# A change to a kernel

A Trainium2 kernel in Tile for eight cores. Each change is traced through the code before it is run; then its result is given, and at the end why.

## The inputs

From the reference program:

~~~python
D_MODEL = 1024
BATCH = 1
SEQ = 512
DEPTH = 2
GRID_W = 64
CTX_LEN = 256
MIX_WIDTH = D_MODEL
RET_WIDTH = MIX_WIDTH // 2
RET_HEADS = 8
RET_HEAD_DIM = RET_WIDTH // RET_HEADS
FOURIER_WIDTH = MIX_WIDTH // 4
FOURIER_GROUPS = 4
CONV_WIDTH = MIX_WIDTH // 4
CONV_GROUPS = 4
CHUNK = 128
ROPE_BASE = 10000.0
FFN_HIDDEN = ((8 * D_MODEL // 3 + 127) // 128) * 128
EPS = 1e-6
Q0 = 0
K0 = Q0 + RET_WIDTH
V0 = K0 + RET_WIDTH
G0 = V0 + RET_WIDTH
F0 = G0 + RET_WIDTH
CB0 = F0 + FOURIER_WIDTH
CC0 = CB0 + CONV_WIDTH
CH0 = CC0 + CONV_WIDTH
IN_WIDTH = CH0 + CONV_WIDTH
kernel_name = 'hybrid_retention_fourier_shortconv_dit'
_drawn_inputs = setup_float32
def setup_float32(seed: int = 0) -> dict:
    key = jax.random.key(0)
    ks = jax.random.split(key, 14)
    f32 = jnp.float32
    def nrm(k, shape, scale):
        return jax.random.normal(k, shape, f32) * scale
    base = np.log(2.0 ** (5.0 + np.arange(RET_HEADS)) - 1.0).astype(np.float32)
    return {
        'x': nrm(ks[0], (BATCH, SEQ, D_MODEL), 1.0),
        'c': nrm(ks[1], (BATCH, D_MODEL), 1.0),
        'ctx': nrm(ks[2], (BATCH, CTX_LEN, D_MODEL), 1.0),
        'c_ctx': nrm(ks[3], (D_MODEL,), 1.0),
        'w_mod': nrm(ks[4], (DEPTH, D_MODEL, 6 * D_MODEL), D_MODEL ** -0.5),
        'b_mod': nrm(ks[5], (DEPTH, 6 * D_MODEL), 0.02),
        'w_in': nrm(ks[6], (DEPTH, D_MODEL, IN_WIDTH), D_MODEL ** -0.5),
        'ret_decay_logit': jnp.asarray(base) + nrm(ks[7], (DEPTH, 2, RET_HEADS), 0.1),
        'mix_conv_w': nrm(ks[8], (DEPTH, 3, CONV_WIDTH), 3 ** -0.5),
        'w_out': nrm(ks[9], (DEPTH, MIX_WIDTH, D_MODEL), MIX_WIDTH ** -0.5),
        'ffn_w_up': nrm(ks[10], (DEPTH, D_MODEL, 2 * FFN_HIDDEN), D_MODEL ** -0.5),
        'ffn_conv_w': nrm(ks[11], (DEPTH, 3, 2 * FFN_HIDDEN), 3 ** -0.5),
        'ffn_w_down': nrm(ks[12], (DEPTH, FFN_HIDDEN, D_MODEL), FFN_HIDDEN ** -0.5),
        'final_norm_g': 1.0 + nrm(ks[13], (D_MODEL,), 0.05),
    }
def setup_float32(seed=0):
    import zlib
    import numpy as np
    out = dict(_drawn_inputs(seed))
    spreads = {}
    factors = {}
    for name, (base, spread) in spreads.items():
        noise = np.random.default_rng([zlib.crc32(name.encode()), seed]).standard_normal(out[name].shape)
        drawn = base * np.exp(spread * noise) if base else spread * noise
        out[name] = __import__('jax').numpy.asarray(drawn.astype(out[name].dtype))
    for name, factor in factors.items():
        out[name] = (out[name] * factor).astype(out[name].dtype)
    return out
def setup_inputs():
    return {k: jnp.asarray(v).astype(jnp.bfloat16) for k, v in setup_float32(0).items()}
~~~

## The kernel

This version passes the check below. Parts that the changes do not touch are left out, as marked.

~~~python
import numpy as np
import ml_dtypes
import concourse.bass as bass
from concourse import mybir
F32 = mybir.dt.float32
BF = mybir.dt.bfloat16
ALU = mybir.AluOpType
ACTF = mybir.ActivationFunctionType
AXES = ("core_a", "core_b", "hbm")
GROUPS = [list(range(8))]
EPS = 1e-6
HP = 352
PS = (128, 128, 96)
def input_shard_spec():
    return {
        "c": (None, AXES),
        "c_ctx": (AXES,),
        "w_mod": (None, AXES, None),
        "ret_decay_logit": (None, None, AXES),
        "mix_conv_w": (None, None, AXES),
        "ffn_w_down": (None, AXES, None),
    }
def _bf(a):
    return np.ascontiguousarray(a.astype(ml_dtypes.bfloat16))
def _tables():
# ... lines 26 to 29 left out
    dft = np.stack([np.cos(ae), -np.sin(ae), np.cos(ao), -np.sin(ao)], axis=1)
    dft = dft.reshape(2, 128, 4, 256).transpose(1, 0, 2, 3)
# ... lines 32 to 40 left out
    cos = np.tile(np.cos(ang), (4, 1))
# ... lines 42 to 49 left out
def kernel(tc, ins, outs):
# ... lines 51 to 60 left out
    with contextlib.ExitStack() as es:
        es.enter_context(tc.manual_schedule(engines={ET.PE, ET.DVE, ET.Activation, ET.SP}))
        W = es.enter_context(tc.sbuf_pool(name="w", bufs=1))
        X = es.enter_context(tc.sbuf_pool(name="xch", bufs=1))
        T = es.enter_context(tc.sbuf_pool(name="tmp", bufs=2))
        PM = es.enter_context(tc.psum_pool(name="pm", bufs=4))
        PA = es.enter_context(tc.psum_pool(name="pa", bufs=2))
        PT = es.enter_context(tc.psum_pool(name="pt", bufs=1))
        PJ = es.enter_context(tc.psum_pool(name="pj", bufs=1))
        dma = nc.sync.dma_start
        V = nc.vector
        misc = W.tile([128, 256], BF, name="misc")
        cc_raw = W.tile([128, 2], BF, name="cc_raw")
        xnat = W.tile([128, 1024], BF, name="xnat")
        wmc = {}
        def load_wm(l, c):
            t = X.tile([128, 2048], BF, name=f"wm{l}{c}", tag="wm", bufs=3)
            if l:
                V.memset(t[0:1, 0:1], 0.0)
            dma(out=t[:], in_=ins["w_mod"][l, :, c * 2048:(c + 1) * 2048])
            wmc[l, c] = t
        brow = W.tile([96, 128], BF, name="brow")
        dl = W.tile([128, 4], BF, name="dl")
        cwrow = W.tile([6, 2, HP], BF, name="cwrow")
        grow = W.tile([8, 128], BF, name="grow")
        mcw = W.tile([128, 6], BF, name="mcw")
        rope = W.tile([128, 2, 512], BF, name="rope")
        dft = W.tile([128, 2, 4, 256], BF, name="dft")
        chd = W.tile([64, 64], BF, name="chd")
        wi = [W.tile([128, 8, 224], BF, name=f"wi{l}") for l in range(2)]
        wv = [W.tile([128, 8, 192], BF, name=f"wv{l}") for l in range(2)]
        wf = [W.tile([128, 8, 64], BF, name=f"wf{l}") for l in range(2)]
        wo = [W.tile([128, 1024], BF, name=f"wo{l}") for l in range(2)]
        wu = [W.tile([128, 8, 2, HP], BF, name=f"wu{l}") for l in range(2)]
        wd = [W.tile([128, 3, 1024], BF, name=f"wd{l}") for l in range(2)]
# ... lines 96 to 108 left out
        def load_wo(l):
            dma(out=wo[l][0:64, :], in_=ins["w_out"][l, bass.ds(pid * 64, 64), :])
            dma(out=wo[l][96:128, :], in_=ins["w_out"][l, bass.ds(pid * 32 + 512, 32), :])
            dma(out=wo[l][64:96, :], in_=ins["w_out"][l, bass.ds(pid * 32 + 768, 32), :])
        def load_up(l, k):
            src = ins["ffn_w_up"][l].rearrange("(k p) n -> p k n", p=128)
            dma(out=wu[l][:, k:k + 4, 0, :], in_=src[:, k:k + 4, bass.ds(pid * HP, HP)])
            dma(out=wu[l][:, k:k + 4, 1, :], in_=src[:, k:k + 4, bass.ds(pid * HP + 2816, HP)])
        def load_down(l):
            for k in range(3):
                dma(out=wd[l][:PS[k], k, :], in_=ins["ffn_w_down"][l, 128 * k:128 * k + PS[k], :])
# ... lines 120 to 131 left out
        perm = misc[:, 128:256]
        def ag(dst, src, pat, stream):
            with tc.collective(replica_groups=GROUPS, shared_outs=[dst], sems=1, stream=stream) as cc:
                (r,) = cc.sems
                inc = cc.remote_dma_broadcast_einops(dst, src, remote_sem=r, repeat=pat)
                cc.wait_inc(r, inc, acquire=[dst])
        def ag2(dst, src, stream):
            with tc.collective(replica_groups=GROUPS, shared_outs=[dst[:]], sems=1, stream=stream) as cc:
                (r,) = cc.sems
                inc = cc.remote_dma_broadcast_einops(dst[:], src, remote_sem=r, repeat="R (p f) c -> S (R p) f c",
                                                     sizes={"f": 2})
                cc.wait_inc(r, inc, acquire=[dst[:]])
        def a2a(dst, src, stream):
            with tc.collective(replica_groups=GROUPS, shared_outs=[dst], sems=1, stream=stream) as cc:
                (r,) = cc.sems
                inc = cc.remote_dma_broadcast_einops(dst, src, remote_sem=r, rearrange="R p S f -> S p R f")
                cc.wait_inc(r, inc, acquire=[dst])
        BN = "CAB"
        I32 = mybir.dt.int32
        C0, C1, C2 = 0.63541677, -0.04858394, 0.00166861
        SV = float(np.sqrt(C2 * 2.0 ** -64))
        QA = C1 * 2.0 ** -64 / SV
        QB = C0 * 2.0 ** -64
        pend = []
        def tick():
            if pend:
                pend.pop(0)()
        def drain():
            while pend:
                tick()
        def neg_rsqrt(src, n, rows=128):
            xe = T.tile([rows, n], F32, name="rq_x", tag=f"rq_x{n}")
            t = T.tile([rows, n], F32, name="rq_t", tag=f"rq_t{n}")
            w = T.tile([rows, n], F32, name="rq_w", tag=f"rq_w{n}")
            r = T.tile([rows, n], F32, name="rq_r", tag=f"rq_r{n}", bufs=3)
            V.tensor_scalar(out=xe[:], in0=src, scalar1=EPS, scalar2=None, op0=ALU.add)
            tick()
            V.tensor_scalar(out=t[:].bitcast(I32), in0=xe[:].bitcast(I32), scalar1=1, scalar2=-1,
                            op0=ALU.logical_shift_right, op1=ALU.bitwise_xor)
            tick()
            V.scalar_tensor_tensor(out=w[:], in0=t[:], scalar=2.0 ** -64, in1=t[:], op0=ALU.mult, op1=ALU.mult)
            tick()
            V.scalar_tensor_tensor(out=w[:], in0=w[:], scalar=SV * 2.0 ** -64, in1=xe[:], op0=ALU.mult, op1=ALU.mult)
            tick()
            V.scalar_tensor_tensor(out=w[:], in0=w[:], scalar=QA, in1=w[:], op0=ALU.add, op1=ALU.mult)
            tick()
            V.scalar_tensor_tensor(out=r[:], in0=w[:], scalar=QB, in1=t[:], op0=ALU.add, op1=ALU.mult)
            tick()
            return r
        epsb = W.tile([128, 1], F32, name="epsb")
        V.memset(epsb[:], EPS)
        def root_a(src, n, rows=128):
            r = T.tile([rows, n], F32, name="rt", tag=f"rt{n}", bufs=3)
            nc.scalar.activation(r[:], src, ACTF.Sqrt, bias=epsb[:rows])
            return r
        def root(src, n, rows=128):
            r = root_a(src, n, rows)
            V.reciprocal(r[:], r[:])
            return r
        def preload(f):
            nc.scalar.activation(dmy[:], lnb[:] if f == ACTF.Silu else epsb[:], f)
        ones = W.tile([128, 128], BF, name="ones")
        V.memset(ones[:], 1.0 / 1024)
        nid = W.tile([128, 128], F32, name="nid")
        lnb = W.tile([128, 1], F32, name="lnb")
        V.memset(lnb[:], float(np.log(0.125)))
        warm_ = W.tile([128, 512], BF, name="warm")
        V.memset(warm_[:], 0.0)
        dmy = W.tile([128, 1], F32, name="dmy")
        nc.scalar.activation(dmy[:], lnb[:], ACTF.Silu)
        cs = W.tile([128, 2], BF, name="cs")
        nc.scalar.activation(cs[:], cc_raw[:], ACTF.Silu)
        pj = PJ.tile([128, 512], F32, name="pj")
        def warm(n):
            for _ in range(n):
                nc.tensor.matmul(pj[:], lhsT=warm_[:, 0:128], rhs=warm_[:], start=True, stop=True)
        nb = W.tile([128, 96], F32, name="nb")
        mod = [W.tile([128, 48, 2], F32, name=f"mod{l}") for l in range(2)]
        mrc = {}
        def mods_send(l, t0, t1, stream):
            mods_go(l, t0, t1, stream, mods_mm(l, t0, t1))
        def mods_mm(l, t0, t1):
            n = t1 - t0
            if l:
                pm_ = PM.tile([128, n, 2], F32, name="pmod", tag="mm")
            else:
                pm_ = PT.tile([128, n, 2], F32, name="pmod", tag="pt")
            for j in range(n):
                nc.tensor.matmul(pm_[:, j, :], lhsT=wmc[l, (t0 + j) // 16][:, ((t0 + j) % 16) * 128:((t0 + j) % 16 + 1) * 128],
                                 rhs=cs[:], start=True, stop=True)
            return pm_
        def mods_go(l, t0, t1, stream, pm_):
            n = t1 - t0
            snd = X.tile([128, n * 2], F32, name=f"ms{l}_{t0}")
            rcv = X.tile([128, 8, n * 2], F32, name=f"mr{n}", tag="mr")
            V.tensor_copy(snd[:], pm_[:].rearrange("p a b -> p (a b)"))
            ag(rcv[:], snd[:], "R p f -> S p R f", stream)
            mrc[l, t0] = rcv
        def mods_recv(l, t0, t1):
            n = t1 - t0
            m = mod[l][:, t0:t1, :]
            V.tensor_reduce(out=m.rearrange("p a b -> p (a b)"), in_=mrc[l, t0][:].rearrange("p r f -> p f r"),
                            axis=mybir.AxisListType.X, op=ALU.add)
            V.tensor_tensor(out=m, in0=nb[:, l * 48 + t0:l * 48 + t1].unsqueeze(2).to_broadcast([128, n, 2]), in1=m,
                            op=ALU.subtract)
        NU = 896
        dif = X.tile([128, NU], F32, name="dif")
        nc.gpsimd.iota(dif[:], pattern=[[1, NU]], base=-384, channel_multiplier=-1,
                       allow_small_or_imprecise_dtypes=True)
        Gm = [W.tile([128, NU], BF, name=f"G{l}") for l in range(2)]
        Gc = [W.tile([128, 640], BF, name=f"Gc{l}") for l in range(2)]
        def mask_a(l):
            a = X.tile([128, NU], F32, name="ma", bufs=2)
            nc.scalar.activation(a[:], dif[:], ACTF.Copy, scale=ld[:, 2 * l:2 * l + 1])
            return a
        def mask_e(l):
            lf, nlb = ld[:, 2 * l:2 * l + 1], nl[:, 2 * l + 1:2 * l + 2]
            e1 = X.tile([128, 640], BF, name="e1")
            e2 = X.tile([128, 640], BF, name="e2")
            nc.scalar.activation(e1[:], dif[:, 0:640], ACTF.Exp, bias=eb_[:, 2 * l:2 * l + 1], scale=lf)
            nc.scalar.activation(e2[:], dif[:, 0:640], ACTF.Exp, bias=eb_[:, 2 * l + 1:2 * l + 2], scale=nlb)
            nc.gpsimd.tensor_tensor(out=Gc[l][:], in0=e1[:], in1=e2[:], op=ALU.add)
        def mask_min(l, a):
            V.scalar_tensor_tensor(out=a[:], in0=dif[:], scalar=nl[:, 2 * l + 1:2 * l + 2], in1=a[:],
                                   op0=ALU.mult, op1=ALU.min)
        def mask_fin(l, a):
            nc.scalar.activation(Gm[l][:], a[:], ACTF.Exp, bias=lnb[:])
            V.scalar_tensor_tensor(out=Gm[l][:, 384:512], in0=ident, scalar=0.125, in1=Gm[l][:, 384:512],
                                   op0=ALU.mult, op1=ALU.add)
        z = W.tile([128, 4], F32, name="dz")
        za = W.tile([128, 4], F32, name="dza")
        ld = W.tile([128, 4], F32, name="ld")
        V.tensor_scalar(out=z[:], in0=dl[:], scalar1=0.0, scalar2=None, op0=ALU.min)
        V.scalar_tensor_tensor(out=za[:], in0=z[:], scalar=2.0, in1=dl[:], op0=ALU.mult, op1=ALU.subtract)
        nl = W.tile([128, 4], F32, name="nl")
        eb_ = W.tile([128, 4], F32, name="eb_")
        def decay_scalars():
            V.tensor_tensor(out=ld[:], in0=z[:], in1=za[:], op=ALU.subtract)
            V.tensor_scalar(out=nl[:], in0=ld[:], scalar1=-1.0, scalar2=None, op0=ALU.mult)
            for l in range(2):
                V.tensor_scalar(out=eb_[:, 2 * l:2 * l + 1], in0=ld[:, 2 * l:2 * l + 1], scalar1=512.0,
                                scalar2=lnb[:], op0=ALU.mult, op1=ALU.add)
                V.tensor_scalar(out=eb_[:, 2 * l + 1:2 * l + 2], in0=ld[:, 2 * l + 1:2 * l + 2], scalar1=256.0,
                                scalar2=lnb[:], op0=ALU.mult, op1=ALU.add)
        sqn = T.tile([96, 1024], BF, name="sqn", tag="xh", bufs=2)
        msn = T.tile([96, 1], F32, name="msn", bufs=1)
# ... lines 278 to 283 left out
        xh = T.tile([96, 1024], BF, name="xh", tag="xh", bufs=2)
        V.tensor_scalar(out=xh[:], in0=xnat[0:96, :], scalar1=rn[:], scalar2=None, op0=ALU.mult)
        mods_send(0, 0, 16, "M")
        decay_scalars()
        def bt(ap):
            return ap.unsqueeze(2).to_broadcast([128, 8, 32])
        def bk(ap):
            return ap.unsqueeze(1).to_broadcast([128, 8, 32])
        ptx = PM.tile([128, 8, 96], BF, name="ptx", tag="mm")
# ... lines 293 to 295 left out
        def send_x(b):
            hs = X.tile([128, 8, 32], BF, name=f"hs{b}")
            if b == 1:
                nc.scalar.copy(hs[:], ptx[:, :, 32 * b:32 * b + 32])
            else:
                V.tensor_copy(hs[:], ptx[:, :, 32 * b:32 * b + 32])
            hb = X.tile([128, 8, 8, 32], BF, name=f"h{b}")
            ag(hb[:], hs[:], "R p a b -> S p R a b", BN[b])
            xg[b] = hb
# ... lines 305 to 310 left out
        xall = W.tile([128, 3, 8, 32], F32, name="xall")
        xr = [xall[:, b] for b in range(3)]
        xrp = {}
        def load_xr_pe():
            p = PM.tile([128, 8, 96], BF, name="ptr", tag="mm")
            for k in range(8):
                nc.tensor.transpose(p[:, k, :], xnat[0:96, k * 128:(k + 1) * 128], ident[0:96, 0:96])
            xrp[0] = p
        def load_xr_out():
            V.tensor_copy(xall[:].rearrange("p b k t -> p k b t"), xrp[0][:].rearrange("p k (b t) -> p k b t", b=3))
        pb = PT.tile([128, 96], BF, name="pb", tag="pt")
        nc.tensor.transpose(pb[:], brow[:], ident[0:96, 0:96])
        V.tensor_scalar(out=nid[:], in0=ident, scalar1=-1.0, scalar2=None, op0=ALU.mult)
        V.tensor_scalar(out=nb[:], in0=pb[:], scalar1=-1.0, scalar2=None, op0=ALU.mult)
# ... lines 325 to 331 left out
        def prep_wi_t(l):
            p1 = (PA if l else PM).tile([64, 8, 128], BF, name="pwf", tag="pa" if l else "mm")
            for k in range(8):
                nc.tensor.transpose(p1[:, k, :], wf[l][:, k, :], ident)
            return p1
        def prep_wi_a(l):
            prep_wi_c(l, prep_wi_t(l))
        def prep_wi_c(l, p1):
            wfT = T.tile([64, 8, 128], BF, name="wfT", tag="xh", bufs=2)
            V.tensor_copy(wfT[:], p1[:])
            wfT_[l] = wfT
        def prep_wi_b(l):
            p2 = PM.tile([128, 8, 64], F32, name="mm", tag="mm")
            for k in range(8):
                nc.tensor.matmul(p2[:, k, :], lhsT=wfT_[l][:, k, :], rhs=chd[:], start=True, stop=True)
            nc.scalar.copy(wv[l][:, :, 64:128], p2[:])
        hbuf = {}
        psh = W.tile([128, 8, 2], F32, name="psh")
        def modulate(b, na=0, np_=0):
            s = 0 if b > 0 else 1
            hm = X.tile([128, 8, 256], BF, name=f"hm{b}", tag=f"rc{b}")
# ... lines 353 to 362 left out
        def gate(ap, after=None):
            if after is None:
                V.memset(ap, 0.0)
            else:
                V.tensor_copy(ap, after)
        def loads0():
            gate(rope[0:1, 0, 0:1])
            dma(out=rope[:], in_=rope_d[:, :, :])
            load_wm(0, 1)
            load_wm(0, 2)
            cwsrc = ins["ffn_conv_w"].rearrange("l t c -> (l t) c")
            dma(out=cwrow[:, 0, :], in_=cwsrc[:, bass.ds(pid * HP, HP)])
            dma(out=cwrow[:, 1, :], in_=cwsrc[:, bass.ds(pid * HP + 2816, HP)])
            dma(out=dft[:], in_=dft_d[:, :, :, :])
            load_wo(0)
        def loads0_ffn():
            gate(wu[0][0:1, 0, 0, 0:1])
            load_up(0, 0)
            load_up(0, 4)
            for h in range(3):
                load_wm(1, h)
            load_wi(1, 1)
        mcwf = W.tile([128, 6], F32, name="mcwf")
        dg = W.tile([128, 6, 32], BF, name="dg")
        def prep_dg():
            nc.gpsimd.tensor_copy(mcwf[0:32, :], mcw[0:32, :])
            for j in range(6):
                nc.gpsimd.tensor_scalar(out=dg[0:32, j, :], in0=ident[0:32, 0:32], scalar1=mcwf[0:32, j:j + 1],
                                        scalar2=None, op0=ALU.mult)
        rbuf, upre = {}, {}
        racc = {}
        def red_pre(b):
            ps = PA.tile([128, 8, 32], F32, name="psum_r", tag="pa")
            nc.tensor.matmul(ps[:].rearrange("p a b -> p (a b)"), lhsT=nid[:], rhs=xr[b].rearrange("p a b -> p (a b)"),
                             start=True, stop=False)
            racc[b] = ps
        def red_sum(b):
            pre = b in racc
            ps = racc.pop(b) if pre else PA.tile([128, 8, 32], F32, name="psum_r", tag="pa")
            for r in range(8):
                nc.tensor.matmul(ps[:].rearrange("p a b -> p (a b)"), lhsT=ident, rhs=rbuf[b][:, r, :],
                                 start=(r == 0 and not pre), stop=(r == 7))
            return ps, pre
        def red(b, mod_sc):
            red_fin(b, mod_sc, red_sum(b))
        def red_fin(b, mod_sc, acc):
            s = 0 if b > 0 else 1
            ps, pre = acc
            sq = T.tile([128, 8, 32], BF, name="sq", bufs=3)
            u = T.tile([128, 8, 32], F32, name="upre", bufs=3)
# ... lines 413 to 421 left out
        def sc_of(l, which):
            o = 24 * which + 8
            return lambda s: mod[l][:, o:o + 8, s]
        def nrm(b, l, which, fill=None):
            s = 0 if b > 0 else 1
            sq, u, acc = upre[b]
            ps = PT.tile([128, 32], F32, name="pn", tag="pt")
            for k in range(8):
                nc.tensor.matmul(ps[:], lhsT=ones[:], rhs=sq[:, k, :], start=(k == 0), stop=(k == 7))
            direct = (b > 0) == (which == 1)
            rs = root(ps[:], 32) if direct else neg_rsqrt(ps[:], 32)
            if fill:
                fill()
            if acc is not None:
                nc.scalar.mul(xr[b], acc[:], -1.0)
            hs = X.tile([128, 32, 8] if which == 0 else [128, 8, 32], BF, name=f"hs{b}")
            h1 = T.tile([128, 8, 32], F32, name="h1")
            V.tensor_tensor(out=h1[:], in0=u[:], in1=bk(rs[:]), op=ALU.mult)
            nsh = bt(mod[l][:, 24 * which:24 * which + 8, s])
            hv = hs[:].rearrange("p t k -> p k t") if which == 0 else hs[:]
            if direct and acc is None:
                V.scalar_tensor_tensor(out=hv, in0=h1[:], scalar=-1.0, in1=nsh, op0=ALU.mult, op1=ALU.subtract)
            else:
                V.tensor_tensor(out=hv, in0=h1[:], in1=nsh, op=ALU.subtract)
            if which == 0:
                hb = X.tile([128, 8, 32, 8], BF, name=f"h{b}")
                hbuf[b] = hb[:].rearrange("p r t k -> p k (r t)")
            else:
                hb = X.tile([128, 8, 8, 32], BF, name=f"h{b}")
                hbuf[b] = hb[:].rearrange("p r k t -> p k r t")
            ag(hb[:], hs[:], "R p a b -> S p R a b", BN[b])
        def proj_evac(b, l, goff, snd, ps, d, on_dve):
            s = 0 if b > 0 else 1
            if on_dve:
                V.tensor_tensor(out=snd[:, :, d:d + 2, :].rearrange("p s d t -> p d s t"),
                                in0=ps[:].rearrange("p d (s t) -> p d s t", s=8),
                                in1=mod[l][:, goff + d:goff + d + 2, s].unsqueeze(2).unsqueeze(3)
                                .to_broadcast([128, 2, 8, 32]), op=ALU.mult)
            else:
                for i in range(2):
                    nc.scalar.activation(snd[:, :, d + i, :], ps[:, i, :].rearrange("p (s t) -> p s t", s=8),
                                         ACTF.Copy, scale=mod[l][:, goff + d + i, s:s + 1])
        def proj_end(b, snd):
            rc = X.tile([128, 8, 256], BF, name=f"rc{b}")
            a2a(rc[:], snd[:].rearrange("p s d t -> p s (d t)"), BN[b])
            rbuf[b] = rc
        def proj_send(b, l, goff, lhs_fn, rhs_fn, nk):
            snd = X.tile([128, 8, 8, 32], BF, name=f"sd{b}")
            pss = []
            for g, ks in enumerate([range(nk - 1), [nk - 1]]):
                for d in range(0, 8, 2):
                    if g == 0:
                        pss.append(PM.tile([128, 2, 256], F32, name="mm", tag="mm"))
# ... lines 475 to 482 left out
        NB = (256, 512)
        qT = [W.tile([64, n], BF, name=f"qT{i}") for i, n in enumerate(NB)]
        kT = W.tile([64, 768], BF, name="kT")
        vf = W.tile([128, 6, 192], BF, name="vf")
        sg = W.tile([128, 6, 64], BF, name="sg")
        ccb = W.tile([96, 768], BF, name="ccb")
        zp = [W.tile([32, n + 2], BF, name=f"zp{i}") for i, n in enumerate(NB)]
# ... lines 490 to 492 left out
        y = [W.tile([128, n], BF, name=f"y{i}") for i, n in enumerate(NB)]
        def hk(b, k):
            return hbuf[b][:, k]
        qk_ = {}
        def inproj_q(b, l, kv_only=False):
            ps = PM.tile([128, 256], F32, name="mm", tag="mm")
            for k in range(8):
                nc.tensor.matmul(ps[:], lhsT=wi[l][:, k, 0:128], rhs=hk(b, k), start=(k == 0), stop=(k == 7))
            if b == 0:
                if not kv_only:
                    nc.scalar.copy(qT[0][:, :], ps[0:64, :])
                nc.scalar.copy(kT[:, 0:256], ps[64:128, :])
                return None
            qk = T.tile([128, 256], BF, name="qk")
            nc.scalar.copy(qk[:], ps[:])
            return qk
        def inproj_a(b, l, kv_only=False, mid=None, post=None):
            c0 = 256 * b
            qk = qk_.pop(b, None) or inproj_q(b, l, kv_only)
            x0 = 256 * (b - 1)
            if mid:
                mid()
            if not kv_only:
                pc = PM.tile([96, 256], F32, name="mm", tag="mm")
                for k in range(8):
                    nc.tensor.matmul(pc[:], lhsT=wi[l][:, k, 128:224], rhs=hk(b, k), start=(k == 0), stop=(k == 7))
            if post:
                post()
            if b > 0:
                pr = PA.tile([128, 256], F32, name="prope", tag="pa")
                nc.tensor.matmul(pr[:], lhsT=perm, rhs=qk[:], start=True, stop=True)
                ra = T.tile([128, 256], BF, name="ra")
                rb = T.tile([128, 256], BF, name="rb")
                V.tensor_tensor(out=ra[:], in0=qk[:], in1=rope[:, 0, x0:x0 + 256], op=ALU.mult)
                V.tensor_tensor(out=rb[:], in0=pr[:], in1=rope[:, 1, x0:x0 + 256], op=ALU.mult)
                V.tensor_tensor(out=qT[1][:, x0:x0 + 256], in0=ra[0:64, :], in1=rb[0:64, :], op=ALU.add)
                V.tensor_tensor(out=kT[:, c0:c0 + 256], in0=ra[64:128, :], in1=rb[64:128, :], op=ALU.add)
            if not kv_only:
                nc.scalar.copy(ccb[0:32, c0:c0 + 256], pc[0:32, :])
                nc.scalar.copy(ccb[64:96, c0:c0 + 256], pc[64:96, :])
                i, z0 = (0, 0) if b == 0 else (1, 256 * (b - 1))
                V.tensor_tensor(out=zp[i][:, 1 + z0:1 + z0 + 256], in0=pc[32:64, :],
                                in1=ccb[0:32, c0:c0 + 256], op=ALU.mult)
        def inproj_b(b, l, kv_only=False, mid=None):
            nv = 64 if kv_only else 192
            pv = PM.tile([128, 2, 192], F32, name="mm", tag="mm")
            for j in range(2):
                if j and mid:
                    mid()
                for k in range(8):
                    nc.tensor.matmul(pv[:, j, 0:nv], lhsT=hbuf[b][:, k, 128 * j:128 * j + 128], rhs=wv[l][:, k, 0:nv],
                                     start=(k == 0), stop=(k == 7))
            V.tensor_copy(vf[:, 2 * b:2 * b + 2, 0:nv], pv[:, :, 0:nv])
        def inproj(b, l, kv_only=False):
            inproj_a(b, l, kv_only)
            inproj_b(b, l, kv_only)
        def gates(i):
            t0, nt = ((0, 2), (2, 4))[i]
            nc.scalar.activation(sg[:, t0:t0 + nt, :], vf[:, t0:t0 + nt, 128:192], ACTF.Silu)
        sts = {}
        def score(i, l, j, how="dve"):
            n = NB[i]
            ps = PM.tile([128, n], F32, name="mm", tag="mm")
            nc.tensor.matmul(ps[:], lhsT=kT[:, 128 * j:128 * j + 128], rhs=qT[i][:, :], start=True, stop=True)
            jt = j if i == 0 else j - 2
            if i == 1 and j < 2:
                g = Gc[l][:, 128 - 128 * j:128 - 128 * j + n]
            else:
                g = Gm[l][:, 384 - 128 * jt:384 - 128 * jt + n]
            st = T.tile([128, n], BF, name="st", tag=f"st{i}", bufs=6 if i else 2)
            if how == "dve":
                V.tensor_tensor(out=st[:], in0=ps[:], in1=g, op=ALU.mult)
            else:
                sr = T.tile([128, n], BF, name="sr", bufs=3)
                nc.scalar.copy(sr[:], ps[:])
                (nc.gpsimd if how == "pool" else V).tensor_tensor(out=st[:], in0=sr[:], in1=g, op=ALU.mult)
            sts[i, j] = st
        po_, pg_, rr_ = {}, {}, {}
        def ov(i, tiles, first, last, halves=(0, 2)):
            for t0 in halves[:NB[i] // 256]:
                if first:
                    po_[i, t0] = PA.tile([128, 2, 64], F32, name="po", tag="pa")
                po = po_[i, t0]
                for jj, j in enumerate(tiles):
                    for t in range(2):
                        nc.tensor.matmul(po[:, t, :], lhsT=sts[i, j][:, 128 * (t0 + t):128 * (t0 + t) + 128],
                                         rhs=vf[:, j, 0:64], start=(first and jj == 0 and t == 0),
                                         stop=(last and jj == len(tiles) - 1 and t == 1))
        def head_sq(i, t0):
            osq = T.tile([128, 2, 64], F32, name="osq")
            nc.scalar.activation(osq[:], po_[i, t0][:], ACTF.Square, scale=0.125)
            ms = T.tile([128, 2], F32, name="ms", bufs=3)
            V.tensor_reduce(out=ms[:], in_=osq[:], axis=mybir.AxisListType.X, op=ALU.add)
            return ms
        def head_mul(i, t0, rr):
            g0 = t0 if i == 0 else t0 + 2
            pg = T.tile([128, 2, 64], BF, name="pg")
            V.tensor_tensor(out=pg[:], in0=po_[i, t0][:], in1=sg[:, g0:g0 + 2, :], op=ALU.mult)
            V.reciprocal(rr[:], rr[:])
            yn = T.tile([128, 2, 64], BF, name="yn", bufs=3)
            for t in range(2):
                V.tensor_scalar(out=yn[:, t, :], in0=pg[:, t, :], scalar1=rr[:, t:t + 1], scalar2=None, op0=ALU.mult)
            rr_[i, t0] = yn
        def head_norm(i, t0=0):
            ms = head_sq(i, t0)
            head_mul(i, t0, root_a(ms[:], 2))
        def head_out(i, t0=0):
            py = PM.tile([64, 2, 128], BF, name="mm", tag="mm")
            for t in range(2):
                nc.tensor.transpose(py[:, t, :], rr_[i, t0][:, t, :], ident)
            nc.scalar.mul(y[i][0:64, 128 * t0:128 * t0 + 256], py[:].rearrange("p a b -> p (a b)"), 1.0)
        def mconv(i, l):
            n = NB[i]
            c0 = 0 if i == 0 else 256
            pc = PM.tile([128, n], F32, name="mm", tag="mm")
            for t in range(3):
                nc.tensor.matmul(pc[64:96, :], lhsT=dg[0:32, 3 * l + t, :], rhs=zp[i][:, t:t + n],
                                 start=(t == 0), stop=(t == 2), tile_position=(0, 64))
            return pc
        def mconv_out(i, pc):
            n = NB[i]
            c0 = 0 if i == 0 else 256
            V.tensor_tensor(out=y[i][64:96, :], in0=pc[64:96, :], in1=ccb[64:96, c0:c0 + n], op=ALU.mult)
        fs_ = {}
        def four_prep():
            fs = T.tile([128, 2, 2, 64], BF, name="fs", bufs=1)
            V.tensor_tensor(out=fs[:, 0], in0=vf[:, 2:4, 64:128], in1=vf[:, 4:6, 64:128], op=ALU.add)
            V.tensor_tensor(out=fs[:, 1], in0=vf[:, 2:4, 64:128], in1=vf[:, 4:6, 64:128], op=ALU.subtract)
            fs_[0] = fs
        def four(i):
            if i == 0:
                pf = PT.tile([128, 256], F32, name="pf", tag="pt")
                for k in range(4):
                    kt, cs_ = divmod(k, 2)
                    nc.tensor.matmul(pf[96:128, :], lhsT=vf[:, kt, 64 + 32 * cs_:96 + 32 * cs_], rhs=dft[:, kt, cs_, :],
                                     start=(k == 0), stop=(k == 3), tile_position=(0, 96))
                nc.scalar.mul(y[0][96:128, :], pf[96:128, :], 1.0 / 16)
            else:
                fs = fs_[0]
                pf = PT.tile([128, 2, 256], F32, name="pf", tag="pt")
                for eo in range(2):
                    for k in range(4):
                        kt, cs_ = divmod(k, 2)
                        nc.tensor.matmul(pf[96:128, eo, :], lhsT=fs[:, eo, kt, 32 * cs_:32 * cs_ + 32],
                                         rhs=dft[:, kt, 2 * eo + cs_, :], start=(k == 0), stop=(k == 3),
                                         tile_position=(0, 96))
                fs_[1] = pf
        def four_out():
            nc.scalar.mul(y[1][96:128, :].rearrange("p (s e) -> p e s", e=2), fs_[1][96:128, :, :], 512.0 ** -0.5)
        wsnd = {}
        def wout(b, l, ds=(0, 2, 4, 6), engs=(0, 1, 0, 1)):
            i, z0 = (0, 0) if b == 0 else (1, 256 * (b - 1))
            if ds[0] == 0:
                wsnd[b] = X.tile([128, 8, 8, 32], BF, name=f"sd{b}")
            for d, e in zip(ds, engs):
                ps = PM.tile([128, 2, 256], F32, name="mm", tag="mm")
                for j in range(2):
                    nc.tensor.matmul(ps[:, j, :], lhsT=wo[l][:, (d + j) * 128:(d + j) * 128 + 128],
                                     rhs=y[i][:, z0:z0 + 256], start=True, stop=True)
                proj_evac(b, l, 16, wsnd[b], ps, d, e)
            if ds[-1] == 6:
                proj_end(b, wsnd[b])
        def finish_mix(l, tiles, first):
            ov(1, tiles, first, True, (0,))
            head_norm(1)
            four_out()
            pc = mconv(1, l)
            ov(1, tiles, first, True, (2,))
            mconv_out(1, pc)
            ms = head_sq(1, 2)
            warm(1)
            head_out(1)
            rt = root_a(ms[:], 2)
            head_mul(1, 2, rt)
            warm(1)
            wout(1, l)
            red_pre(1)
            head_out(1, 2)
            if l == 0:
                score(0, 0, 0)
                score(0, 0, 1)
                four(0)
            else:
                warm(1)
            wout(2, l)
            if l == 0:
                mconv_out(0, mconv(0, 0))
        cw = W.tile([128, 3, 2, 6], F32, name="cw")
        dcv = W.tile([128, 2, 3, 3, 128], BF, name="dcv")
        def prep_dcv(l):
            for p in range(1 if l else 0, 3):
                for t in range(3):
                    V.tensor_scalar(out=dcv[:PS[p], l, p, t, 0:PS[p]], in0=ident[:PS[p], :PS[p]],
                                    scalar1=cw[:PS[p], p, 1, 3 * l + t:3 * l + t + 1], scalar2=None, op0=ALU.mult)
        def prep_cw():
            pc = PT.tile([128, 3, 2, 6], BF, name="pcw", tag="pt")
            for k in range(3):
                for v in range(2):
                    nc.tensor.transpose(pc[:PS[k], k, v, :], cwrow[:, v, 128 * k:128 * k + PS[k]], ident[0:6, 0:6])
            V.tensor_copy(cw[:, 0:2], pc[:, 0:2])
            V.tensor_copy(cw[:96, 2], pc[:96, 2])
        ub = [W.tile([128, 3, 2, n + 2], BF, name=f"ub{i}") for i, n in enumerate(NB)]
        for i, n in enumerate(NB):
            nc.gpsimd.memset(ub[i][:, :, :, 0:1], 0.0)
            nc.gpsimd.memset(ub[i][:, :, :, n + 1:n + 2], 0.0)
        aT = [W.tile([128, 3, n], BF, name=f"aT{i}") for i, n in enumerate(NB)]
        def up(b, l, p, mid=None):
            i, z0 = (0, 0) if b == 0 else (1, 256 * (b - 1))
            m = PS[p]
            ps = PM.tile([128, 2, 256], F32, name="mm", tag="mm")
            for v in range(2):
                if v and mid:
                    mid()
                for k in range(8):
                    nc.tensor.matmul(ps[:m, v, :], lhsT=wu[l][:, k, v, 128 * p:128 * p + m], rhs=hk(b, k),
                                     start=(k == 0), stop=(k == 7))
            nc.scalar.copy(ub[i][:m, p, :, 1 + z0:1 + z0 + 256], ps[:m])
        cvs = {}
        def fconv_mid(b, l, p, on_pe):
            i = 0 if b == 0 else 1
            t0, t1 = ((0, 256), (0, 255), (255, 512))[b]
            m = PS[p]
            cv = T.tile([128, 2, 258], BF, name="cv", bufs=3)
            for v in ((0,) if on_pe else (1, 0)):
                nc.scalar.activation(cv[:m, v, 0:t1 - t0], ub[i][:m, p, v, t0 + 1:t1 + 1], ACTF.Copy,
                                     scale=cw[:m, p, v, 3 * l + 1:3 * l + 2])
            cvs[b, p] = (cv, on_pe)
        def fconv(b, l, p):
# ... lines 721 to 725 left out
            sl = T.tile([128, 258], BF, name="sl")
            if on_pe:
                pg = PA.tile([128, 257], F32, name="pgc", tag="pa")
# ... lines 729 to 731 left out
            def tap(t, v):
                V.scalar_tensor_tensor(out=cv[:m, v, 0:n], in0=ub[i][:m, p, v, t0 + t:t1 + t],
                                       scalar=cw[:m, p, v, 3 * l + t:3 * l + t + 1], in1=cv[:m, v, 0:n],
                                       op0=ALU.mult, op1=ALU.add)
            def fin():
                nc.scalar.activation(sl[:m, 0:n], pg[:m, 0:n] if on_pe else cv[:m, 1, 0:n], ACTF.Silu)
                V.tensor_tensor(out=aT[i][:m, p, t0:t1], in0=cv[:m, 0, 0:n], in1=sl[:m, 0:n], op=ALU.mult)
            return [lambda t=t, v=v: tap(t, v) for v in ((0,) if on_pe else (1, 0)) for t in (0, 2)] + [fin]
        def fconv_all(b, l, p):
            for f in fconv(b, l, p):
                f()
        def down(b, l):
            i, z0 = (0, 0) if b == 0 else (1, 256 * (b - 1))
            proj_send(b, l, 40, lambda k, d: wd[l][:PS[k], k, d * 128:d * 128 + 128],
                      lambda k: aT[i][:PS[k], k, z0:z0 + 256], 3)
        mods_recv(0, 0, 16)
        V.tensor_scalar(out=psh[:], in0=mod[0][:, 0:8, :], scalar1=-1.0, scalar2=None, op0=ALU.mult)
        load_xr_pe()
        load_xr_out()
        warm(5)
        modulate(0, 2)
        loads0()
        modulate(1, 2)
        inproj_a(0, 0, post=lambda: prep_wi_a(0))
        modulate(2, 3)
        inproj_a(1, 0, mid=lambda: prep_wi_b(0))
        a1 = mask_a(1)
        mask_e(1)
# ... lines 760 to 769 left out
        inproj_b(2, 0)
        preload(ACTF.Silu)
        four_prep()
        score(1, 0, 2, "pool")
        score(1, 0, 3)
        score(1, 0, 4, "pool")
        score(1, 0, 5)
        score(1, 0, 0, "act")
        score(1, 0, 1)
        mods_recv(0, 16, 48)
        gates(1)
        gates(0)
        preload(ACTF.Sqrt)
        four(1)
        finish_mix(0, (2, 3, 5, 1, 0, 4), True)
        red(1, sc_of(0, 1))
        ov(0, (0, 1), True, True)
        ctx = {}
        def fill_mix():
            ctx["ms"] = head_sq(0, 0)
            ctx["rr"] = root_a(ctx["ms"][:], 2)
        nrm(1, 0, 1, fill_mix)
        gate(wv[1][0:1, 0, 0:1])
        load_wi(1, 2)
        gate(wd[0][0:1, 0, 0:1])
        load_down(0)
        head_mul(0, 0, ctx["rr"])
        warm(3)
        pmod1 = mods_mm(1, 0, 48)
        mods_go(1, 0, 48, "M", pmod1)
        prep_cw()
        head_out(0)
        acc2 = red_sum(2)
        wout(0, 0, engs=(1, 0, 1, 0))
        red_fin(2, sc_of(0, 1), acc2)
        def ffn_chain(units, l, pe_units, hooks=None):
            prev = None
            for n_, u in enumerate(units):
                up(u[0], l, u[1])
                fconv_mid(u[0], l, u[1], u in pe_units)
# ... lines 810 to 815 left out
            def last():
                fconv_all(prev[0], l, prev[1])
            return last
        def loads1_c():
            gate(wu[1][0:1, 0, 0, 0:1], ub[1][0:1, 0, 0, 1:2])
            load_up(1, 0)
            load_up(1, 4)
        def loads1_b():
            gate(wi[1][0:1, 0, 0:1])
            load_wi(1, 0)
            load_wo(1)
        def loads1_d():
            gate(wd[1][0:1, 0, 0:1])
            load_down(1)
            dma(out=grow[:], in_=ins["final_norm_g"].rearrange("(t c) -> t c", c=128))
        AB = [(b, p) for b in (1, 2) for p in range(3)]
        last = ffn_chain(AB + [(0, 0)], 0, ((1, 2), (2, 1), (2, 2)), {
            0: (lambda: mods_recv(1, 0, 48), lambda: prep_dcv(0), lambda: nrm(2, 0, 1), lambda: preload(ACTF.Silu),
                lambda: prep_wi_a(1)),
            1: (loads1_c, lambda: red(0, sc_of(0, 1)), lambda: prep_wi_b(1)),
            2: (lambda: nrm(0, 0, 1),), 3: (loads1_b,), 4: (loads1_d,)})
        down(1, 0)
        last()
        down(2, 0)
        red(1, sc_of(1, 0))
        up(0, 0, 1, lambda: nrm(1, 1, 0))
        fconv_mid(0, 0, 1, True)
        red(2, sc_of(1, 0))
        pend.extend(fconv(0, 0, 1))
        up(0, 0, 2, lambda: nrm(2, 1, 0))
        drain()
        fconv_mid(0, 0, 2, True)
        qk_[1] = inproj_q(1, 1)
        fconv_all(0, 0, 2)
        preload(ACTF.Sqrt)
        down(0, 0)
        prep_dcv(1)
        inproj_a(1, 1)
        inproj_b(1, 1)
        red(0, sc_of(1, 0))
        inproj_a(2, 1, mid=lambda: (nrm(0, 1, 0), preload(ACTF.Silu)))
        inproj_b(2, 1)
        four_prep()
        score(1, 1, 2, "pool")
        score(1, 1, 4)
        score(1, 1, 3, "pool")
        score(1, 1, 5)
        gates(1)
        preload(ACTF.Sqrt)
        inproj_a(0, 1, kv_only=True)
        inproj_b(0, 1, kv_only=True)
        score(1, 1, 0)
        score(1, 1, 1, "act")
        four(1)
        ov(1, (4, 5, 2, 3), True, False)
        finish_mix(1, (0, 1), False)
        red(1, sc_of(1, 1))
        warm(1)
        nrm(1, 1, 1)
        warm(2)
        red(2, sc_of(1, 1))
        warm(3)
        nrm(2, 1, 1)
        preload(ACTF.Silu)
        warm(3)
        gT = W.tile([128, 2, 8], F32, name="gT")
        pgt = PT.tile([128, 8], BF, name="pg", tag="pt")
        nc.tensor.transpose(pgt[:], grow[:], ident[0:8, 0:8])
        for i in range(2):
            V.tensor_scalar(out=gT[:, i], in0=pgt[:], scalar1=2.0 * i - 1, scalar2=None, op0=ALU.mult)
        ffn_chain(AB, 1, ((2, 1), (2, 2)))()
        preload(ACTF.Sqrt)
        down(1, 1)
        down(2, 1)
        def red_out(b, halves=None):
            sq = T.tile([128, 8, 32], BF, name="sq", bufs=3)
            u = T.tile([128, 8, 32], BF, name="uo")
            def bh(h):
                return gT[:, 0, 4 * h:4 * h + 4].unsqueeze(2).to_broadcast([128, 4, 32])
# ... lines 895 to 909 left out
        def stat_out(b, sq, u):
            ps = PT.tile([32, 1], F32, name="pn", tag="pt")
            for k in range(8):
                nc.tensor.matmul(ps[:], lhsT=sq[:, k, :], rhs=ones[:, 0:1], start=(k == 0), stop=(k == 7))
            pfs = []
            for h in range(2):
                pf = PM.tile([32, 4, 128], BF, name="pfo", tag="mm")
                for k in range(4):
                    nc.tensor.transpose(pf[:, k, :], u[:, 4 * h + k, :], ident)
                pfs.append(pf)
            rs = root(ps[:], 1, 32)
            return pfs, rs
        so, frs = {}, {}
        hp = None
        for b in (1, 2):
            so[b] = red_out(b, hp)
            if b == 1:
                hp = []
                for h in range(2):
                    ps = PM.tile([128, 4, 32], F32, name="psum_h", tag="mm")
# ... lines 930 to 934 left out
            fn = X.tile([32, 1024], BF, name=f"fn{b}", tag=f"sd{b}")
# ... lines 936 to 938 left out
            fr = X.tile([128, 2, 1024], BF, name=f"fr{b}", tag="wm", bufs=3)
# ... lines 940 to 946 left out
~~~

## The check

Each version is built for the chip and then run in the instruction-level simulator with its race detector on. The run must end, and the outputs must be finite and agree with the reference within bounds. A version can fail by a data race, a semaphore race, a deadlock, NaN or inf, wrong values, a read of memory that it has not written, or a refusal by the build. The simulator fills memory that was never written with NaN and refuses most reads of bytes that still belong to an earlier tile. Tile gives a tile its slot at its first write; tiles of one tag take their slots in the order in which the code first writes them, while other ready work may be reordered; a deadlock over slots is found when the kernel is built. The race detector takes semaphore waits and drains, with what follows from them, as order. Queue order serves between TensorE's matmuls and transposes, except in the row-tile case below; on another engine it does not order a compute instruction's write after an earlier compute instruction's read, whatever the distance. It also counts as data races, when nothing orders them, two engines on one PSUM bank and 32-partition quadrant, reads included; two matmuls from different row tiles of one tiling mode into one bank and quadrant; and two Pool instructions in which different Q7 cores both read or both write the same 16 partitions, the cores being counted from each operand's start partition. A wait on an engine's compute instruction covers its earlier compute instructions. Most reads of SBUF or PSUM bytes last written under another tensor's name are refused, padding included.

## Change 1, to the kernel above

~~~diff
--- before.py
+++ after.py
@@ -546,8 +546,7 @@
         def inproj(b, l, kv_only=False):
             inproj_a(b, l, kv_only)
             inproj_b(b, l, kv_only)
-        def gates(i):
-            t0, nt = ((0, 2), (2, 4))[i]
+        def gates(t0, nt):
             nc.scalar.activation(sg[:, t0:t0 + nt, :], vf[:, t0:t0 + nt, 128:192], ACTF.Silu)
         sts = {}
         def score(i, l, j, how="dve"):
@@ -567,6 +566,23 @@
                 nc.scalar.copy(sr[:], ps[:])
                 (nc.gpsimd if how == "pool" else V).tensor_tensor(out=st[:], in0=sr[:], in1=g, op=ALU.mult)
             sts[i, j] = st
+        def score2(l, js, h, how="dve"):
+            z0 = 256 * h
+            ps = PM.tile([128, 2, 256], F32, name="mm", tag="mm")
+            for jj, j in enumerate(js):
+                nc.tensor.matmul(ps[:, jj, :], lhsT=kT[:, 128 * j:128 * j + 128], rhs=qT[1][:, z0:z0 + 256],
+                                 start=True, stop=True)
+                if (1, j) not in sts or h == 0:
+                    sts[1, j] = T.tile([128, 512], BF, name="st", tag="st1", bufs=6)
+            src = ps
+            if how != "dve":
+                src = T.tile([128, 2, 256], BF, name="sr", bufs=3)
+                nc.scalar.copy(src[:], ps[:])
+            for jj, j in enumerate(js):
+                g0 = (128 - 128 * j if j < 2 else 384 - 128 * (j - 2)) + z0
+                g = (Gc if j < 2 else Gm)[l][:, g0:g0 + 256]
+                (nc.gpsimd if how == "pool" else V).tensor_tensor(out=sts[1, j][:, z0:z0 + 256], in0=src[:, jj, :],
+                                                                  in1=g, op=ALU.mult)
         po_, pg_, rr_ = {}, {}, {}
         def ov(i, tiles, first, last, halves=(0, 2)):
             for t0 in halves[:NB[i] // 256]:
@@ -596,11 +612,20 @@
         def head_norm(i, t0=0):
             ms = head_sq(i, t0)
             head_mul(i, t0, root_a(ms[:], 2))
-        def head_out(i, t0=0):
+        def head_mul_neg(i, t0, ms):
+            g0 = t0 if i == 0 else t0 + 2
+            pg = T.tile([128, 2, 64], BF, name="pg")
+            pend.append(lambda: V.tensor_tensor(out=pg[:], in0=po_[i, t0][:], in1=sg[:, g0:g0 + 2, :], op=ALU.mult))
+            rr = neg_rsqrt(ms[:], 2)
+            yn = T.tile([128, 2, 64], BF, name="yn", bufs=3)
+            for t in range(2):
+                V.tensor_scalar(out=yn[:, t, :], in0=pg[:, t, :], scalar1=rr[:, t:t + 1], scalar2=None, op0=ALU.mult)
+            rr_[i, t0] = yn
+        def head_out(i, t0=0, sign=1.0):
             py = PM.tile([64, 2, 128], BF, name="mm", tag="mm")
             for t in range(2):
                 nc.tensor.transpose(py[:, t, :], rr_[i, t0][:, t, :], ident)
-            nc.scalar.mul(y[i][0:64, 128 * t0:128 * t0 + 256], py[:].rearrange("p a b -> p (a b)"), 1.0)
+            nc.scalar.mul(y[i][0:64, 128 * t0:128 * t0 + 256], py[:].rearrange("p a b -> p (a b)"), sign)
         def mconv(i, l):
             n = NB[i]
             c0 = 0 if i == 0 else 256
@@ -614,29 +639,27 @@
             c0 = 0 if i == 0 else 256
             V.tensor_tensor(out=y[i][64:96, :], in0=pc[64:96, :], in1=ccb[64:96, c0:c0 + n], op=ALU.mult)
         fs_ = {}
-        def four_prep():
+        def four_prep(eng):
             fs = T.tile([128, 2, 2, 64], BF, name="fs", bufs=1)
-            V.tensor_tensor(out=fs[:, 0], in0=vf[:, 2:4, 64:128], in1=vf[:, 4:6, 64:128], op=ALU.add)
-            V.tensor_tensor(out=fs[:, 1], in0=vf[:, 2:4, 64:128], in1=vf[:, 4:6, 64:128], op=ALU.subtract)
+            eng.tensor_tensor(out=fs[:, 0], in0=vf[:, 2:4, 64:128], in1=vf[:, 4:6, 64:128], op=ALU.add)
+            eng.tensor_tensor(out=fs[:, 1], in0=vf[:, 2:4, 64:128], in1=vf[:, 4:6, 64:128], op=ALU.subtract)
             fs_[0] = fs
-        def four(i):
-            if i == 0:
-                pf = PT.tile([128, 256], F32, name="pf", tag="pt")
-                for k in range(4):
-                    kt, cs_ = divmod(k, 2)
-                    nc.tensor.matmul(pf[96:128, :], lhsT=vf[:, kt, 64 + 32 * cs_:96 + 32 * cs_], rhs=dft[:, kt, cs_, :],
-                                     start=(k == 0), stop=(k == 3), tile_position=(0, 96))
-                nc.scalar.mul(y[0][96:128, :], pf[96:128, :], 1.0 / 16)
-            else:
-                fs = fs_[0]
-                pf = PT.tile([128, 2, 256], F32, name="pf", tag="pt")
-                for eo in range(2):
-                    for k in range(4):
-                        kt, cs_ = divmod(k, 2)
-                        nc.tensor.matmul(pf[96:128, eo, :], lhsT=fs[:, eo, kt, 32 * cs_:32 * cs_ + 32],
-                                         rhs=dft[:, kt, 2 * eo + cs_, :], start=(k == 0), stop=(k == 3),
-                                         tile_position=(0, 96))
-                fs_[1] = pf
+        def four0():
+            pf = PT.tile([128, 256], F32, name="pf", tag="pt")
+            for k in range(4):
+                kt, cs_ = divmod(k, 2)
+                nc.tensor.matmul(pf[96:128, :], lhsT=vf[:, kt, 64 + 32 * cs_:96 + 32 * cs_], rhs=dft[:, kt, cs_, :],
+                                 start=(k == 0), stop=(k == 3), tile_position=(0, 96))
+            nc.scalar.mul(y[0][96:128, :], pf[96:128, :], 1.0 / 16)
+        def four(eo):
+            fs = fs_[0]
+            if eo == 0:
+                fs_[1] = PT.tile([128, 2, 256], F32, name="pf", tag="pt")
+            for k in range(4):
+                kt, cs_ = divmod(k, 2)
+                nc.tensor.matmul(fs_[1][96:128, eo, :], lhsT=fs[:, eo, kt, 32 * cs_:32 * cs_ + 32],
+                                 rhs=dft[:, kt, 2 * eo + cs_, :], start=(k == 0), stop=(k == 3),
+                                 tile_position=(0, 96))
         def four_out():
             nc.scalar.mul(y[1][96:128, :].rearrange("p (s e) -> p e s", e=2), fs_[1][96:128, :, :], 512.0 ** -0.5)
         wsnd = {}
@@ -652,16 +675,20 @@
                 proj_evac(b, l, 16, wsnd[b], ps, d, e)
             if ds[-1] == 6:
                 proj_end(b, wsnd[b])
-        def finish_mix(l, tiles, first):
+        def finish_mix(l, tiles, first, post=None):
             ov(1, tiles, first, True, (0,))
-            head_norm(1)
+            ms = head_sq(1, 0)
+            preload(ACTF.Sqrt)
+            head_mul_neg(1, 0, ms)
+            four(1)
+            pc = mconv(1, l)
+            if post:
+                post()
+            ov(1, tiles, first, True, (2,))
             four_out()
-            pc = mconv(1, l)
-            ov(1, tiles, first, True, (2,))
             mconv_out(1, pc)
             ms = head_sq(1, 2)
-            warm(1)
-            head_out(1)
+            head_out(1, 0, -1.0)
             rt = root_a(ms[:], 2)
             head_mul(1, 2, rt)
             warm(1)
@@ -671,7 +698,7 @@
             if l == 0:
                 score(0, 0, 0)
                 score(0, 0, 1)
-                four(0)
+                four0()
             else:
                 warm(1)
             wout(2, l)
@@ -769,19 +796,19 @@
         inproj_a(2, 0)
         inproj_b(2, 0)
         preload(ACTF.Silu)
-        four_prep()
-        score(1, 0, 2, "pool")
-        score(1, 0, 3)
-        score(1, 0, 4, "pool")
-        score(1, 0, 5)
-        score(1, 0, 0, "act")
-        score(1, 0, 1)
+        gates(2, 2)
+        gates(0, 2)
+        gates(4, 2)
+        four_prep(nc.gpsimd)
+        score2(0, (2, 3), 0)
+        score2(0, (4, 5), 0, "act")
+        score2(0, (0, 1), 0)
+        score2(0, (2, 3), 1, "pool")
+        score2(0, (4, 5), 1, "pool")
+        score2(0, (0, 1), 1, "pool")
         mods_recv(0, 16, 48)
-        gates(1)
-        gates(0)
-        preload(ACTF.Sqrt)
-        four(1)
-        finish_mix(0, (2, 3, 5, 1, 0, 4), True)
+        four(0)
+        finish_mix(0, (2, 3, 0, 1, 4, 5), True)
         red(1, sc_of(0, 1))
         ov(0, (0, 1), True, True)
         ctx = {}
@@ -855,20 +882,21 @@
         red(0, sc_of(1, 0))
         inproj_a(2, 1, mid=lambda: (nrm(0, 1, 0), preload(ACTF.Silu)))
         inproj_b(2, 1)
-        four_prep()
-        score(1, 1, 2, "pool")
-        score(1, 1, 4)
-        score(1, 1, 3, "pool")
-        score(1, 1, 5)
-        gates(1)
-        preload(ACTF.Sqrt)
+        four_prep(nc.gpsimd)
+        gates(2, 4)
+        score2(1, (2, 3), 0)
+        score2(1, (4, 5), 0, "act")
+        score2(1, (2, 3), 1, "pool")
+        score2(1, (4, 5), 1, "pool")
         inproj_a(0, 1, kv_only=True)
         inproj_b(0, 1, kv_only=True)
-        score(1, 1, 0)
-        score(1, 1, 1, "act")
-        four(1)
-        ov(1, (4, 5, 2, 3), True, False)
-        finish_mix(1, (0, 1), False)
+        score2(1, (0, 1), 0)
+        ov(1, (2, 3, 4, 5), True, False, (0,))
+        four(0)
+        def late():
+            score2(1, (0, 1), 1, "act")
+            ov(1, (2, 3, 4, 5), True, False, (2,))
+        finish_mix(1, (0, 1), False, late)
         red(1, sc_of(1, 1))
         warm(1)
         nrm(1, 1, 1)
~~~

### Trace

1. The diff, hunk by hunk.
 - `gates(t0, nt)` takes a tile range; it touches `sg` and `vf`.
 - New `score2(l, js, h, how)`: one PM bank (`mm`, 4 slots) holds two 256-column scores, `sr` has 3 slots, `st1` has 6, each `st` filled in two halves.
 - New `head_mul_neg`: `pg`, `pend`, `rq_*2` tiles, `yn`. `head_out` gains `sign`.
 - `four_prep(eng)` goes to Pool. `four(i)` is split into `four0()` and `four(eo)`, with one PT slot held between `four(0)` and `four(1)`.
 - `finish_mix` is reordered and gains a `post` hook.
 - The two call sequences (layers 0 and 1) change.

2. `gates`. Layer 0 calls (2,2), (0,2), (4,2), so `sg` rows 0..5 are written; layer 1 calls (2,4), rows 2..5. `head_mul` for `i == 1` reads rows `t0 + 2`: 2..3 and 4..5. `head_mul(0, 0, ...)` reads 0..1 in layer 0 only. The `vf` tiles 0..5 come from `inproj_b`; the calls for b = 0, 1 in layer 0 are in left-out lines, but the earlier `gates(1)` and `gates(0)` needed the same rows, and `inproj_b(2, 0)` is printed before. All printed callers use the new signature.

3. `score2` indices. The tile is 2*256*4 = 2048 bytes, exactly one bank.
 - j=0, h=1: `g0` = 128+256 = 384, ending at 640, the width of `Gc`. j=1, h=0: 0..256.
 - j=2, h=1: 384+256 = 640, ending at 896 = `NU`. j=5, h=0: 0..256; h=1: 256..512.
 These agree with the old slices, cut at column 256. The output columns `z0:z0 + 256` match the `qT` columns.

4. Do two `start=True` matmuls in one bank spoil each other? The second clears the bits of the whole bank on its quadrants but not the data, as the Trainium skill's PSUM page says. Each score is a single finished matmul, so nothing is later added to columns 0..255. Both are issued before the first read of the bank, and readers are ordered by Tile's bank tracking.

5. Tile identity of `st`. Layer 0, h=0: `(1, j) not in sts` creates six tiles in order 2,3,4,5,0,1. At h=1 the key exists and `h == 0` is false, so the same tile is filled. Layer 1, h=0 creates new ones in the same order; all six slots were last read by `ov` of layer 0's `finish_mix`, far earlier. The first writes are all DVE instructions in code order (`how` is "dve" or "act" for every h=0 call). No cycle arises there.
 Are unwritten halves read? `ov` with t0=0 reads columns 0..255, and with t0=2 reads 256..511. In layer 1, `ov(1, (2, 3, 4, 5), True, False, (0,))` needs only h=0 halves. The h=1 halves of 2..5 come from the Pool calls, and those of 0,1 from `late()`, before `ov(..., (0,1), ..., (2,))`. Every half is written before its reader.

6. `sr` slots. Layer 0 uses one "act" then three "pool": the fourth needs the first released by DVE multiplies, which wait only on that ACT copy. Layer 1: act, pool, pool, act in `late()`; the same argument holds. Pool reads only SBUF `sr` and `Gm`/`Gc`, never PSUM, since the copy replaces `src`. All operands start at partition 0, so each Q7 core keeps its own 16 partitions.

7. `four_prep(nc.gpsimd)`. Inputs and output are bf16 in SBUF, legal for Pool. `fs` has one slot; layer 1's first Pool write waits for layer 0's `four(1)` matmuls, issued long before. The readers are matmuls, and Tile makes the cross-engine wait.

8. `four(eo)`. `four(0)` allocates PT and fills columns 0..255 in partitions 96..127; `four(1)` starts with `start` and clears bits, but group 0 is already closed with k=3. Does anything else take the only PT slot before `four_out`? Layer 0: `four(0)`, `ov`, `head_sq`, `head_mul_neg`, `four(1)`, `mconv` (PM), `ov`, `four_out`. None uses PT. Layer 1 adds `late()`, using PM and PA only. `four0()` comes after `four_out`. No slot deadlock.

9. PA slots (2). Layer 0: `po[1,0]`, then `po[1,2]`; `red_pre(1)` is third and needs `po[1,0]` released. Its readers are `head_sq` and the `pg` multiply, both issued before `red_pre`. In layer 1 `po[1,0]` stays open across `four(0)`, and `po[1,2]` opens in `late()`. Between, no PA user appears. The accumulation of `po[1,0]` over two `ov` calls has `start` only at jj=0, t=0 of the first; the t=1 columns find clear bits and overwrite. Bank and bits are not touched in between.

10. PM slots. `pc` of `mconv` is held through `late()`, whose score takes one more, and until `mconv_out`. Four slots suffice: nothing between waits for `mconv_out`.
 DVE order in layer 1: reduce, `neg_rsqrt` with `pg`, `yn`, the `late()` multiplies, `mconv_out`. ACT order: Square, preload, the `late()` copy, `four_out`, Square. PE order: `ov`, `four(1)`, `mconv`, scores, `ov`. Each wait points to an earlier item in that code order. `mconv` runs in row tile 0 of 32 rows, but its bank is taken only after the former tile's evacuation, which is a semaphore wait, so no row-tile pair is unordered.

11. Does `pend` hold foreign work, or fail to run `pg`? Layer 0's `finish_mix` precedes any printed extension. Later, `drain()` empties the list after `pend.extend(fconv(0, 0, 1))`, and nothing printed extends it before layer 1's `finish_mix`. So the appended lambda is first, and the first `tick()` after the EPS add runs it. `pg` is written before the two `yn` multiplies read it.

12. Sign. In `neg_rsqrt` the logical shift followed by xor with -1 sets the sign bit, so `t` and the result are negative. `nrm` confirms this: the `direct` path with `root` multiplies by -1 when `acc is None`, while the other subtracts directly. `head_mul_neg(1, 0, ms)` thus yields negated `yn`, and `head_out(1, 0, -1.0)` restores it. The second half uses `root_a` with `V.reciprocal` and the default sign 1.0. Both add EPS to `ms`, whose 0.125 scale squares to 1/64. The added `rq_*2` tiles hold 8 bytes per partition each, before padding; the space total cannot be formed from the printed lines.

13. `preload(ACTF.Sqrt)` only moves; `Square` and `Copy` need no new state. The removed `warm` calls write only `pj`, which nobody reads.

14. Weighing. No step left a fault. The riskiest new access is the half-filled `st` tile read by `ov` in layer 1, closed by `late()` writing columns 256..511 of j=0,1 before the second-half `ov`; next is the held PT slot, closed by `four_out` preceding any other PT tile. The left-out lines are the rest of the risk. The forecast is a pass.

Verdict before the run: it passes the check (chance of passing: 88 in 100).

### Result

The version passed the check.

## Why change 1 passed

A near version read memory that it had not written, or went out of bounds:

~~~text
concourse.bass_interp.WorkerFailure: Worker process crashed during simulation: 1 (exit code 1), 3 (exit code 1), 5 (exit code 1), 6 (exit code 1)
Worker 1 raised RuntimeError: Attempt to read data for sbuf tensor mod0_173 (id: 38) accessed memory that's uninitialized
(The other workers' errors are in this exception's `raised`, and on stderr.)
~~~

From that version to this one:

~~~diff
--- before.py
+++ after.py
@@ -806,8 +806,8 @@
         score2(0, (2, 3), 1, "pool")
         score2(0, (4, 5), 1, "pool")
-        score2(0, (0, 1), 1)
+        score2(0, (0, 1), 1, "pool")
+        mods_recv(0, 16, 48)
         four(0)
         finish_mix(0, (2, 3, 0, 1, 4, 5), True)
-        mods_recv(0, 16, 48)
         red(1, sc_of(0, 1))
         ov(0, (0, 1), True, True)
~~~

The riskiest spot is not in the score tiles but in who fills `mod[0]` rows 16 to 47 before they are read. `finish_mix` calls `wout(1, l)` and `wout(2, l)`, and `wout` calls `proj_evac(b, l, 16, ...)`, which reads `mod[l][:, goff + d:goff + d + 2, s]`: rows 16 to 23 of `mod0`. Those rows are written only by `mods_recv(0, 16, 48)`; the printed `mods_recv(0, 0, 16)` fills rows 0 to 15.

The near version called `mods_recv(0, 16, 48)` after `finish_mix(0, (2, 3, 0, 1, 4, 5), True)`. Tile derives a read-after-write dependency from the order in which the code writes the instructions, so a reader traced before its writer gets no wait on it. The message says it: "sbuf tensor mod0_173" was read while "uninitialized". The reading instruction is not named; likely it is an evacuation in `wout(1, l)`.

This version keeps `mods_recv(0, 16, 48)` before `four(0)` and `finish_mix`, as the kernel before the change did. The other changed line of the same hunk, `score2(0, (0, 1), 1, "pool")`, sends the scores through an ACT copy into `sr` and multiplies on Pool instead of DVE; it does not touch `mod`. The rule comes from the code's order and the check's refusal of unwritten reads. What a chip would read there is not shown by this run.

The trace in hindsight. The forecast was right, but the trace did not close the risk that the near version shows: no step checks who writes rows 16 to 47 of `mod[0]` before `wout` reads rows 16 to 23. Step 14's ranking names `st` and the PT slot instead. Steps 2 and 14 lean on left-out lines for `vf` and the remaining risk. The pass settles the doubts about slots in steps 5, 6, 8 and 9.

To carry over. When a change reorders calls around a long helper such as `finish_mix`, list every buffer its inner calls read, `mod` rows through `proj_evac` included, and check that the call which writes those rows still stands earlier in the code.
